# A change to a kernel

A Trainium2 kernel in raw Bass. Each change is traced through the code before it is run; then its result is given, and at the end why.

## The inputs

From the reference program:

~~~python
D_MODEL = 1024
BATCH = 1
SEQ = 256
DEPTH = 1
EPS = 1e-6
CHUNK = 128
SSD_INNER = D_MODEL
SSD_HEADDIM = 64
SSD_HEADS = SSD_INNER // SSD_HEADDIM
SSD_GROUPS = 2
SSD_STATE = 128
SSD_CONV = 4
SSD_CONV_DIM = SSD_INNER + 2 * SSD_GROUPS * SSD_STATE
LRU_WIDTH = D_MODEL
LRU_BLOCKS = 4
LRU_BLOCK = LRU_WIDTH // LRU_BLOCKS
LRU_CONV = 4
LRU_C = 8.0
RET_HEADS = 4
RET_QK_DIM = D_MODEL // (2 * RET_HEADS)
RET_V_DIM = D_MODEL // RET_HEADS
RET_WIDTH = RET_HEADS * RET_V_DIM
ROPE_BASE = 10000.0
FFN_DIM = 3 * D_MODEL
FFN_CONV = 3
N_BRANCHES = 3
IN_SPLITS = (SSD_INNER, SSD_CONV_DIM, SSD_HEADS, LRU_WIDTH, LRU_WIDTH,
             RET_HEADS * RET_QK_DIM, RET_HEADS * RET_QK_DIM, RET_WIDTH, RET_WIDTH,
             N_BRANCHES * D_MODEL)
IN_PROJ_DIM = sum(IN_SPLITS)
DEPTH_2 = 2
CTX_LEN = 256
GRID_W = 64
CONV_W = D_MODEL // 4
CONV_K = 31
MLSTM_DH = 64
MLSTM_W = D_MODEL // 4
MLSTM_HEADS = MLSTM_W // MLSTM_DH
MLSTM_CHUNK = 64
DIFF_DH = 64
Q_BLOCK = 128
def setup_inputs(seed=0):
    out = dict(first_inputs(seed))
    for name, value in second_inputs(seed + 1).items():
        if name != "x":
            out[name + "_2"] = value
    return out
def setup_inputs(seed=0):
    import zlib
    import numpy as np
    out = dict(_drawn_inputs(seed))
    spreads = {}
    factors = {'ssd_conv_b': 3.247,
     'ssd_norm': 4.365,
     'lru_b_a': 8.0,
     'lru_b_i': 8.0,
     'norm_ffn': 3.254,
     'ffn_conv_b': 4.229,
     'norm1_g_2': 5.349,
     'norm2_g_2': 4.538,
     'conv_b_2': 7.593,
     'conv_ln_g_2': 8.0,
     'conv_ln_b_2': 8.0,
     'mlstm_norm_g_2': 8.0,
     'diff_norm_g_2': 7.104,
     'final_g_2': 2.966}
    for name, (base, spread) in spreads.items():
        noise = np.random.default_rng([zlib.crc32(name.encode()), seed]).standard_normal(out[name].shape)
        drawn = base * np.exp(spread * noise) if base else spread * noise
        out[name] = jnp.asarray(drawn.astype(out[name].dtype))
    for name, factor in factors.items():
        out[name] = (out[name] * factor).astype(out[name].dtype)
    return out
~~~

## The kernel

This version passes the check below. Parts that the changes do not touch are left out, as marked.

~~~python
import math
from contextlib import ExitStack
import numpy as np
import concourse.bass as bass
from concourse import mybir
F32 = mybir.dt.float32
F32R = mybir.dt.float32r
U32 = mybir.dt.uint32
ALU = mybir.AluOpType
ACT = mybir.ActivationFunctionType
AX = mybir.AxisListType
P = 128
D = 1024
KT = D // P
T = 256
TT = T // P
# ... lines 17 to 24 left out
ML_H, ML_D = 4, 64
DF_H = 4
CONV_K = 31
PEER_H, TOPK, NK = 8, 16, 128
LAYERS = 2
def small_columns():
    cols = {}
    at = 0
# ... lines 33 to 46 left out
SMALL, N_SMALL = small_columns()
def const_columns():
    cols = {}
    at = 0
# ... lines 51 to 111 left out
        self.tensor, self.size, self.at = tensor, size, 0
    def take(self, *shape):
        n = int(np.prod(shape))
        assert self.at + n <= self.size, (self.at, n, self.size)
        ap = self.tensor[:, self.at:self.at + n]
        self.at += n
        if len(shape) == 2:
            return ap.rearrange("p (a b) -> p a b", b=shape[1])
        if len(shape) == 3:
            return ap.rearrange("p (a b c) -> p a b c", b=shape[1], c=shape[2])
        return ap
def linker(eng, sem):
    n = [0]
    def link(ins):
        n[0] += 1
        ins.then_inc(sem, 1)
        eng.wait_ge(sem, n[0])
    return link
def build(nc, x, smalls, consts, mix_tables, tables, axial, w_in1, w_lru, w_br, w_o1, w_f1, w_f2, ada, w_in2,
          w_out2, w_q2, keys2, peer_u, peer_v, lam, out):
    ctx = ExitStack()
    with ctx:
        def sb(name, shape):
            return ctx.enter_context(nc.sbuf_tensor(name, shape, F32))
        def pair_of(name, shape):
            at = (nc.sbuf_base + 31) // 32 * 32
            return sb(name, shape), nc.alloc_sbuf_tensor_at(name + "_r", shape, F32R, offset=at)
        CS = sb("CS", [P, N_CONST])
        SM = sb("SM", [P, N_SMALL])
        ones = sb("ones", [P, P])
        eps = sb("eps", [P, 8])
        MODS = sb("MODS", [P, LAYERS, 48, 2])
# ... lines 144 to 146 left out
        X = sb("X", [P, KT, 2, T])
        H, H_r = pair_of("H", [P, KT, 2, T])
        n_arena = 36600
        cond = H[:, 2, 0, :].rearrange("p (a b) -> p a b", b=32)
        arena_at = (nc.sbuf_base + 31) // 32 * 32
        arena = sb("arena", [P, n_arena])
        bank = [ctx.enter_context(nc.psum_tensor(f"bank{i}", [P, 512], F32)) for i in range(8)]
# ... lines 154 to 158 left out
        def sm(name):
            o, n = SMALL[name]
            return SM[:, o:o + n]
# ... lines 162 to 164 left out
        ident = cc("ident")
# ... lines 166 to 208 left out
        def col(n, kt, width=P):
# ... lines 210 to 220 left out
        def low(eng, n0, m, a_hi, lows, pre=0):
# ... lines 222 to 263 left out
        class Phase:
            def __init__(self, *names):
                self.names = names
            def __enter__(self):
                self.sems = [nc.alloc_semaphore(n) for n in self.names]
                self.block = nc.Block()
                return (self.block.__enter__(), *self.sems)
            def __exit__(self, *e):
                self.block.__exit__(*e)
                for s in self.sems:
                    nc.gpsimd.sem_clear(s)
                    nc.release_semaphore(s)
# ... lines 276 to 279 left out
        def rms_phase(jobs, parts=None):
            n0 = used[0]
            with Phase("squares", "sums", "roots", "v_chain", "normed", "highs", "first_hi", "first_lo") as (
# ... lines 283 to 321 left out
                def _(dve):
# ... lines 323 to 326 left out
                    for j, (src, dst, gain, shift) in enumerate(jobs):
# ... lines 328 to 332 left out
                        if parts is not None:
                            for kt in range(KT):
                                dve.wait_ge(highs, KT * j + kt + 1)
# ... lines 336 to 341 left out
        A = Space(arena, n_arena)
        with Phase("loaded") as (block, loaded):
            @block.sync
            def _(sp):
                sp.dma_start(X[:, :, 1, :], x[:, :, 1, :]).then_inc(loaded, 16)
# ... lines 347 to 391 left out
        with Phase("tables_in", "by_act", "by_dve", "a_chain", "v_chain", "dt_soft", "a_hi", "p_lo") as (
                block, tables_in, by_act, by_dve, a_chain, v_chain, dt_soft, a_hi, p_lo):
            sems = {"act": by_act, "dve": by_dve}
            @block.sync
            def _(sp):
                for i in range(4):
                    stream(sp, 24 + 4 * i)
                    k = slice(2 * i, 2 * i + 2)
                    sp.dma_start(X[:, k, 0, :], x[:, k, 0, :]).then_inc(tables_in, 16)
# ... lines 401 to 424 left out
            def _(dve):
# ... lines 426 to 428 left out
                dve.tensor_scalar(dtT, bank[0][0:SSD_H, 0:T], sm("dt_bias")[0:SSD_H], None, ALU.add).then_inc(by_dve, 1)
                for b in range(1, 21):
                    _, dst, i = kinds[b]
                    w, bias, nb = (("ssd_conv_w", "ssd_conv_b", 12) if dst is xbc else ("lru_conv_w", "lru_conv_b", 8))
# ... lines 433 to 441 left out
                    ins.then_inc(by_dve, 1)
# ... lines 443 to 447 left out
            def _(act):
                link = linker(act, a_chain)
                for b in range(85):
                    f, dst, i = kinds[b]
                    if b == 5:
                        act.wait_ge(by_dve, 1)
# ... lines 454 to 456 left out
                    if b == 10:
                        act.activation(acsT, acsT, ACT.Ln, bias=1.0).then_inc(dt_soft, 1)
                    if b == 37:
                        for c in range(12):
                            act.wait_ge(by_dve, c + 2)
# ... lines 462 to 468 left out
        A.at = mixer_mark
# ... lines 470 to 477 left out
        with Phase("v_pad", "a_cond", "small_t", "xs_t", "cb_ps", "bc_ps", "y_ps", "yt_ps", "v_small", "v_xs", "v_cb", "v_seg",
# ... lines 479 to 535 left out
            def _(act):
                act.wait_ge(v_pad, 1)
                act.activation(cond[:, :, 0:2], sm("cond").rearrange("p (a b) -> p a b", b=2), ACT.Silu).then_inc(a_cond, 1)
# ... lines 539 to 544 left out
                for t in range(TT):
                    for c in range(2):
                        act.activation(y_tok[:, t, c * 512:(c + 1) * 512], bank[2 * t + c][:, :],
                                       ACT.Copy).then_inc(a_ytok, 1)
# ... lines 549 to 593 left out
        A.at = mixer_mark
        rms_phase([(lambda kt: xbc[:, kt, :], lambda kt: xbc[:, kt, :], column("ssd_norm"), None)])
        A.at = mixer_mark
# ... lines 597 to 600 left out
        with Phase("v_c", "a_lam", "v_r", "a_r", "a_sp", "v_sp", "gates_ps", "a_gates", "a_exp", "v_u2",
# ... lines 602 to 632 left out
            def _(act):
# ... lines 634 to 637 left out
                act.activation(sp_l[:, 0, :], sp_l[:, 0, :], ACT.Ln, bias=1.0).then_inc(a_sp, 1)
                for o in range(LRU_O):
# ... lines 640 to 643 left out
                    act.activation(r_g[:, o, :], bank[o % 4][:, 0:T], ACT.Sigmoid,
                                   bias=sm("lru_b_a")[:, o:o + 1]).then_inc(a_gates, 1)
                    act.activation(i_g[:, o, :], bank[o % 4][:, T:2 * T], ACT.Sigmoid,
                                   bias=sm("lru_b_i")[:, o:o + 1]).then_inc(a_gates, 1)
                act.wait_ge(v_sp, 1)
                act.wait_ge(a_gates, 16)
                for o in range(LRU_O):
                    act.activation(u_t[:, o, :], r_g[:, o, :], ACT.Tanh, scale=sp_l[:, 1, o:o + 1]).then_inc(a_r, 1)
                act.wait_ge(a_r, 8)
                for o in range(LRU_O):
                    act.activation(r_g[:, o, :], r_g[:, o, :], ACT.Exp, scale=sp_l[:, 2, o:o + 1]).then_inc(a_exp, 1)
                for o in range(LRU_O):
                    act.wait_ge(v_u2, o + 1)
                    act.activation(u_t[:, o, :], u_t[:, o, :], ACT.Sqrt).then_inc(a_sqrt, 1)
# ... lines 658 to 690 left out
        A.at = mixer_mark
# ... lines 692 to 699 left out
        with Phase("rot_ps", "v_rot", "rotated", "vt_ps", "a_vt", "sc_ps", "v_sc", "y_ps", "a_y", "a_sq", "norm_ps",
# ... lines 701 to 754 left out
            def _(act):
                for b in range(8):
                    act.wait_ge(vt_ps, b + 1)
                    act.activation(v_tok[:, :, b * P:(b + 1) * P],
                                   bank[2 + b % 2][:, 0:T].rearrange("p (t c) -> p t c", t=TT), ACT.Copy).then_inc(a_vt, 1)
                for h in range(RET_H):
                    act.wait_ge(y_ps, h + 1)
                    act.activation(y_ret[:, 2 * h:2 * h + 2, :],
                                   bank[h % 2][:, :].rearrange("p (t c) -> p t c", t=2), ACT.Copy).then_inc(a_y, 1)
# ... lines 764 to 766 left out
                    act.activation(ysq[:, h % 2, :, :], y_ret[:, 2 * h:2 * h + 2, :], ACT.Square).then_inc(a_sq, 1)
                for h in range(RET_H):
                    act.wait_ge(v_inv, h + 1)
                    act.activation(rs_r[:, h, :], rs_r[:, h, :], ACT.Sqrt).then_inc(a_root, 1)
            @block.vector
            def _(dve):
# ... lines 773 to 791 left out
                for h in range(RET_H):
                    dve.wait_ge(norm_ps, h + 1)
                    link(dve.tensor_scalar(rs_r[:, h, :], bank[4 + h % 2][:, 0:T], 1.0 / T, EPS, ALU.mult, ALU.add))
                    dve.reciprocal(rs_r[:, h, :], rs_r[:, h, :]).then_inc(v_inv, 1)
# ... lines 796 to 805 left out
        with Phase("by_dve", "v_chain") as (block, by_dve, v_chain):
# ... lines 807 to 812 left out
            def _(pe):
                for b in range(24):
                    evac_wait(pe, {"dve": by_dve}, ["dve"] * 24, b, 4)
                    product(pe, n0 + b, bank[b % 4][:, 0:T], lambda kt: branches[b // 8][:, kt, :])
            @block.vector
            def _(dve):
                link = linker(dve, v_chain)
                for b in range(24):
                    br, d = 2 - b // 8, b % 8
                    dve.wait_ge(blocks_done, n0 + b + 1)
                    if b < 8:
                        dve.tensor_tensor(merged[:, d, :], bank[b % 4][:, 0:T], gates[:, br * 8 + d, :],
                                          ALU.mult).then_inc(by_dve, 1)
                    else:
                        dve.tensor_tensor(tm, bank[b % 4][:, 0:T], gates[:, br * 8 + d, :], ALU.mult).then_inc(by_dve, 1)
                        dve.wait_ge(by_dve, b + 1)
                        link(dve.tensor_tensor(merged[:, d, :], merged[:, d, :], tm, ALU.add))
        used[0] += 24
        def residual(n, rhs, gain=None, streams=(1,), kgroups=1):
# ... lines 832 to 834 left out
            with Phase("by_dve") as (block, by_dve):
# ... lines 836 to 839 left out
                def _(pe):
                    for d in range(n):
                        if d >= 4:
                            pe.wait_ge(by_dve, (d - 3) * len(streams))
                        for g in range(kgroups):
                            arrived(pe, n0 + d * kgroups + g)
                            for kt in range(KT):
                                mm = pe.matmul(bank[d % 4][:, 0:width], col(n0 + d * kgroups + g, kt),
                                               rhs(g * KT + kt), start=(g == 0 and kt == 0),
                                               stop=(g == kgroups - 1 and kt == KT - 1))
                            mm.then_inc(blocks_done, 1)
                @block.vector
                def _(dve):
                    for d in range(n):
                        dve.wait_ge(blocks_done, n0 + (d + 1) * kgroups)
                        for j, s in enumerate(streams):
                            ps = bank[d % 4][:, j * T:(j + 1) * T]
                            if gain is None:
                                dve.tensor_tensor(X[:, d, s, :], X[:, d, s, :], ps, ALU.add).then_inc(by_dve, 1)
                            else:
                                dve.scalar_tensor_tensor(X[:, d, s, :], ps, gain(d, s), X[:, d, s, :], ALU.mult,
                                                         ALU.add).then_inc(by_dve, 1)
            used[0] += n * kgroups
        def lambda_init(l):
            return 0.8 - 0.6 * math.exp(-0.3 * l)
        def lambda_of(l):
            return eps[:, 1 + l:2 + l]
# ... lines 867 to 872 stand in the diff
        A.take(FFN_T, T)
        n0 = used[0]
        with Phase("v_conv", "a_gelu", "by_dve", "v_chain", "a_hi", "p_lo", "a_fhi") as (
                block, v_conv, a_gelu, by_dve, v_chain, a_hi, p_lo, a_fhi):
            @block.sync
            def _(sp):
                stream(sp, 48)
            @block.tensor
            def _(pe):
                for b in range(48):
                    if b >= 6:
                        pe.wait_ge(by_dve if b % 2 else v_conv, (b - 6) // 2 + 1)
                    product3(pe, n0, b, p_lo, bank[b % 6][:, 0:T], h_hi, h_lo)
            @block.gpsimd
            def _(pool):
                for b in range(NH, 49):
                    low(pool, n0, b, a_hi, p_lo, pre=NH)
            @block.scalar
            def _(act):
                def keep_high(i):
                    act.wait_ge(by_dve, i + 1)
                    act.activation(f_hi[:, i, :], f[:, i, :], ACT.Copy).then_inc(a_fhi, 1)
                for i in range(FFN_T):
                    if 2 * i + 3 < 49:
                        high(act, n0, 2 * i + 3, a_hi)
# ... lines 898 to 901 left out
                    if 2 * i + 4 < 49:
                        high(act, n0, 2 * i + 4, a_hi)
# ... lines 904 to 906 left out
            def _(dve):
                link = linker(dve, v_chain)
                def up(i):
                    dve.wait_ge(a_gelu, i + 1)
                    dve.wait_ge(blocks_done, n0 + 2 * i + 2)
                    dve.tensor_tensor(f[:, i, :], f[:, i, :], bank[(2 * i + 1) % 6][:, 0:T], ALU.mult).then_inc(by_dve, 1)
                def keep_low(i):
                    dve.wait_ge(a_fhi, i + 1)
                    dve.tensor_tensor(f_lo[:, i, :], f[:, i, :], f_hi[:, i, :].bitcast(F32), ALU.subtract)
                for i in range(FFN_T):
                    y, ps = f[:, i, :], bank[2 * i % 6]
                    w = sm("ffn_conv_w")
                    dve.wait_ge(blocks_done, n0 + 2 * i + 1)
                    link(dve.tensor_scalar(y, ps[:, 0:T], w[:, 48 + i:49 + i], sm("ffn_conv_b")[:, i:i + 1],
# ... lines 921 to 927 left out
                    if 2 <= i < FFN_T - 1:
                        keep_low(i - 2)
                up(FFN_T - 1)
                for i in range(FFN_T - 3, FFN_T):
                    keep_low(i)
# ... lines 933 to 940 stand in the diff
                    sp.dma_start(lamt[:, l, :], lam[l]).then_inc(lam_in, 16)
                stream(sp, 24)
                sp.wait_ge(lam_in, 16 * LAYERS)
            @block.tensor
            def _(pe):
                for b in range(24):
                    d, g = b // 3, b % 3
                    if g == 0 and d >= 4:
                        pe.wait_ge(by_dve, d - 3)
                    if b >= 1:
                        pe.wait_ge(v_lo, b)
                    hi, lo, o = ring_hi[:, b % NH, :], ring_lo[:, (n0 + b) % NS, :], bank[d % 4][:, 0:T]
                    for kt in range(KT):
                        k, c = slice(kt * P, (kt + 1) * P), g * KT + kt
                        pe.matmul(o, hi[:, k], f_hi[:, c, :], start=(c == 0), stop=False)
# ... lines 956 to 961 stand in the diff
                    high(act, n0, b, a_hi)
# ... lines 963 to 971 stand in the diff
                for b in range(1, 5):
                    low(dve, n0, b, a_hi, v_lo, pre=1)
                lp = lamt.rearrange("p l (a b c) -> p (l a) b c", a=2, b=2)
                dve.wait_ge(lam_in, 16 * LAYERS)
                link(dve.tensor_tensor(prod, lp[:, :, 0, :], lp[:, :, 1, :], ALU.mult))
                dve.tensor_reduce(lam2.rearrange("p l a -> p (l a)"), prod, AX.X, ALU.add).then_inc(v_lam, 1)
# ... lines 978 to 989 stand in the diff
                            nl = lambda_of(l)
# ... lines 991 to 997 stand in the diff
            lam_init = lambda_init(l)
            streams = (1,) if last else (0, 1)
            t0 = T if last else 0
            A.at = 0
            mod = MODS[:, l, :, :]
            nlam = lambda_of(l)
            layer_mark = A.at
            A.at = layer_mark
            def norm_jobs(gain, first, ss):
                return [((lambda kt, s=s: X[:, kt, s, :]), (lambda kt, s=s: H[:, kt, s, :]),
                         (lambda kt, s=s: mod[:, gain + kt, s:s + 1]), (lambda kt, s=s: mod[:, first + kt, s:s + 1])) for s in ss]
# ... lines 1009 to 1015 stand in the diff
            u_pad = A.take(2, 2, T + CONV_K - 1)
            u_sig = A.take(2, 2 * T)
            mq, mk, mv, mo = (A.take(2, 2 * T) for _ in range(4))
            dq, dk, dv = (A.take(4, 2 * T) for _ in range(3))
            ig = A.take(2 * T)[0:36]
# ... lines 1021 to 1033 left out
            kinds += [(ACT.Copy, mv, i) for i in range(2)]
            kinds += [(ACT.Copy, m, i) for m in (dv, dq, dk) for i in range(4)]
            kinds += [(ACT.Copy, m, i) for m in (mk, mq) for i in range(2)]
# ... lines 1037 to 1042 left out
            with Phase("by_act", "by_dve", "padded", "tables_in", "v_tap", "a_hi", "v_lo", "a_soft", "v_state", "a_en",
                       "tok_ps", "vt_ps", "a_vt", "rot_ps", "v_rot", "v_chain", "a_chain", "mean_ps", "v_cent", "a_csq",
                       "var_ps", "a_root", "v_norm") as (
                    block, by_act, by_dve, padded, tables_in, v_tap, a_hi, v_lo, a_soft, v_state, a_en, tok_ps, vt_ps,
# ... lines 1047 to 1061 left out
                def _(pe):
# ... lines 1063 to 1084 left out
                    for b in range(25):
                        evac_wait(pe, {"act": by_act, "dve": by_dve}, evac, b, 4)
# ... lines 1087 to 1098 left out
                        if b == 20:
                            pe.wait_ge(v_tap, 2 * CONV_K)
                            for i in range(2):
                                mm = pe.matmul(bank[4][:, t0:], ones[:, :], acc[:, i, t0:], start=(i == 0), stop=(i == 1))
                            mm.then_inc(mean_ps, 1)
                        if b == 22:
                            pe.wait_ge(v_cent, 2)
                            for i in range(2):
                                pe.wait_ge(a_csq, i + 1)
                                mm = pe.matmul(bank[4][:, t0:], ones[:, :], csq[:, i, t0:], start=(i == 0), stop=(i == 1))
# ... lines 1109 to 1112 left out
                def _(act):
                    link = linker(act, a_chain)
                    def keep_values(n):
                        act.wait_ge(vt_ps, n + 1)
                        if n < 2:
                            act.wait_ge(padded, 3)
                            act.activation(v_aug[:, :, 2 * n:2 * n + 2, 0:ML_D],
                                           bank[7][:, :].rearrange("p (t h e) -> p t h e", t=4, h=2), ACT.Copy).then_inc(a_vt, 1)
                        else:
# ... lines 1122 to 1127 stand in the diff
                                           scale=ML_D ** -0.5 if dst is mk else 1.0).then_inc(by_act, 1)
                        if b + NH < 25:
                            high(act, n0, b + NH, a_hi)
                        if b == 0:
                            act.wait_ge(by_dve, 1)
                            link(act.activation(Lt, fg, ACT.Abs))
                            link(act.activation(Lt, Lt, ACT.Exp, scale=-1.0))
                            act.activation(Lt, Lt, ACT.Ln, bias=1.0).then_inc(a_soft, 1)
# ... lines 1136 to 1143 stand in the diff
                                act.activation(csq[:, i, t0:], acc[:, i, t0:], ACT.Square, scale=T ** -0.5).then_inc(a_csq, 1)
                        if b == 23:
                            act.wait_ge(var_ps, 1)
                            act.activation(crs[:, t0:], bank[4][:, t0:], ACT.Sqrt, bias=eps[:, 0:1]).then_inc(a_root, 1)
                    for i in range(2):
                        act.wait_ge(v_norm, i + 1)
                        act.activation(mix[:, i, t0:], acc[:, i, t0:], ACT.Silu, bias=sm(f"ln_b{l}")[:, i:i + 1])
                @block.vector
                def _(dve):
                    link = linker(dve, v_chain)
                    gb = sm(f"gate_b{l}")
                    dve.wait_ge(blocks_done, n0 + 1)
                    dve.tensor_scalar(ig, bank[0][0:36, :], gb[0:36], None, ALU.add)
                    dve.tensor_scalar(fg, bank[0][64:100, :], gb[64:100], None, ALU.add).then_inc(by_dve, 1)
                    low(dve, n0, 3, a_hi, v_lo, pre=NH)
                    dve.wait_ge(a_soft, 1)
                    dve.wait_ge(padded, 1)
                    link(dve.scalar_tensor_tensor(Lt, fg, 0.0, Lt, ALU.min, ALU.subtract))
# ... lines 1162 to 1169 left out
                    link(dve.tensor_tensor(ig, ig, Bt, ALU.subtract))
# ... lines 1171 to 1173 left out
                    for i in range(2):
# ... lines 1175 to 1177 left out
                        dve.tensor_tensor(u_pad[:, i, streams[0]:, CONV_K // 2:CONV_K // 2 + T],
                                          bank[3 - 3 * i][:, t0:].rearrange("p (s t) -> p s t", t=T),
                                          u_sig[:, i, t0:].rearrange("p (s t) -> p s t", t=T), ALU.mult).then_inc(by_dve, 1)
                    low(dve, n0, 6, a_hi, v_lo, pre=NH)
                    dve.wait_ge(by_dve, 3)
                    lows = iter(range(7, 20))
                    w = sm(f"conv_w{l}")
                    for k in range(CONV_K):
                        for i in range(2):
# ... lines 1187 to 1189 left out
                            if k == 0:
                                dve.tensor_scalar(y, src, tap, sm(f"conv_b{l}")[:, i:i + 1], ALU.mult, ALU.add).then_inc(v_tap, 1)
# ... lines 1192 to 1269 left out
            with Phase("bc_ps", "sc_ps", "v_z", "a_w", "v_w", "pv_ps", "v_h", "v_chain", "v_hn", "ht_ps", "v_mean", "a_mean",
# ... lines 1271 to 1363 left out
                def _(act):
# ... lines 1365 to 1370 left out
                    def softmax(n):
# ... lines 1372 to 1374 left out
                        for s in range(2):
                            act.wait_ge(v_max, 2 * n + s + 1)
                            act.activation(E[:, n % 2, s, 0:nk], bank[4 + s][:, 0:nk], ACT.Exp,
                                           bias=stats[:, n % 2, s:s + 1], scale=0.125,
                                           accum_out=stats[:, n % 2, 2 + s:3 + s]).then_inc(a_exp, 1)
                    def keep_weights(n):
# ... lines 1381 to 1384 left out
                        act.activation(pT[:, n % 2, 0:nk], bank[6][:, 0:nk], ACT.Copy).then_inc(a_pt, 1)
# ... lines 1386 to 1409 left out
                    act.activation(ms, ms, ACT.Sqrt).then_inc(a_mean, 1)
# ... lines 1411 to 1414 left out
                def _(dve):
# ... lines 1416 to 1522 left out
                    dve.reciprocal(ms, ms).then_inc(v_mean, 1)
                    dve.wait_ge(a_mean, 1)
                    dve.tensor_tensor(hv, hv, mv_.unsqueeze(2).to_broadcast([P, 4 * tall, ML_D]), ALU.mult).then_inc(v_hn, 1)
# ... lines 1526 to 1538 left out
            for s in streams:
# ... lines 1540 to 1547 left out
                W_hi, W_lo = (nc.alloc_sbuf_tensor_at(f"w_{part}{l}{s}", [P, 4, T], F32R,
                                                      offset=arena_at + 4 * (A.at + i * 4 * T))
# ... lines 1550 to 1563 left out
                found = [work.take(3, PEER_H * TOPK) for _ in range(TT)]
# ... lines 1565 to 1569 left out
                wts = SM[:, 0:T]
                n0 = used[0]
                u0, v0 = 8, 8 + NK
                C0, QUADS = 48, T // 4
# ... lines 1574 to 1578 left out
                with Phase("keys_in", "by_q", "s_ps", "a_s", "v_read", "v_diff", "a_e", "v_found", "t_ps", "a_t",
# ... lines 1580 to 1592 left out
                    def _(pool):
                        def low(m, it=None):
                            pool.wait_ge(a_hi, turns(it, m + 1 - NH))
                            slot = (n0 + m) % NS
                            pool.tensor_tensor(ring_lo[:, slot, :], ring[:, slot, :], ring_hi[:, m % NH, :].bitcast(F32),
                                               ALU.subtract).then_inc(p_lo, 1)
# ... lines 1599 to 1604 left out
                    def _(pe):
                        def parts_of(m, o):
                            hi, lo = ring_hi[:, m % NH, :], ring_lo[:, (n0 + m) % NS, :]
                            for kt in range(KT):
# ... lines 1609 to 1611 left out
                                mm = pe.matmul(o, lo[:, k], x_hi_[:, kt, :], start=False, stop=(kt == KT - 1))
# ... lines 1613 to 1622 left out
                        def up(c, it=None):
                            if it is None and c >= C0:
                                pe.wait_ge(v_ulo, c - C0 + 1)
# ... lines 1626 to 1628 left out
                                pe.wait_ge(by_q, c + 5)
                            else:
                                pe.wait_ge(a_gelu, turns(it, c - 3))
                            parts_of(u0 + c, bank[4 + c % 4][:, 0:T])
                        def turn_found(n):
                            pe.wait_ge(v_found, n + 1)
# ... lines 1635 to 1644 stand in the diff
                                mm = pe.matmul(bank[q % 4][:, u * P:(u + 1) * P], hotA[:, q % 2, u, :], hotB[:, q % 2, u, :],
                                               start=True, stop=True)
                            mm.then_inc(g_ps, 1)
                        def down(c, it=None):
                            m = v0 + c
                            pe.wait_ge(v_lo, turns(it, c + 1))
# ... lines 1651 to 1654 left out
                            for t in range(TT):
# ... lines 1656 to 1711 left out
                    def _(act):
                        def high(m, it=None):
# ... lines 1714 to 1716 left out
                            act.activation(ring_hi[:, m % NH, :], ring[:, (n0 + m) % NS, :], ACT.Copy).then_inc(a_hi, 1)
# ... lines 1718 to 1722 left out
                        def keep_scores(n):
                            for b in range(4):
                                act.wait_ge(s_ps, 2 * n + b % 2 + 1)
                                act.activation(SC[n][:, 8 * (b % 2) + b // 2:8 * (b % 2) + 8:2, :],
                                               bank[b][:, :].rearrange("p (h n) -> p h n", h=4), ACT.Copy).then_inc(a_s, 1)
                        def softmax(n):
                            act.wait_ge(v_diff, n + 1)
                            act.activation(top[n], top[n], ACT.Exp).then_inc(a_e, 1)
# ... lines 1731 to 1738 stand in the diff
                            high(b + NH)
                        gelu(0)
                        keep_scores(0)
                        gelu(1)
                        gelu(2)
                        keep_scores(1)
# ... lines 1745 to 1754 left out
                        for c in range(40, C0):
                            gelu(c)
                        keep_found(1)
                        def gelu_late(c):
                            t = 4 * built(c)
                            act.wait_ge(blocks_done, n0 + u0 + c + 1)
                            if c >= C0 + 4:
                                act.wait_ge(v_late, c - C0 - 3)
# ... lines 1763 to 1767 left out
                        def keep_rest(q):
                            act.wait_ge(v_g, q + 1)
                            f = first_row[q]
                            act.activation(S[:, f:, 4 * q:4 * q + 4],
                                           bank[q % 4][:, :].rearrange("p (t k) -> p k t", t=4)[:, f:, :],
                                           ACT.Copy).then_inc(a_rest, 1)
                        def weights(c, it=None):
# ... lines 1775 to 1777 left out
                            act.activation(W_hi[:, c % 4, :], w, ACT.Copy).then_inc(a_whi, 1)
# ... lines 1779 to 1787 left out
                        act.wait_ge(v_late, NK - C0)
                        def early_act(k):
                            if ahead and k < KT:
                                act.activation(S[:, k, :], X[:, k, e, :], ACT.Square, scale=D ** -0.5).then_inc(e_sq, 1)
                            if ahead and k == 14:
                                act.wait_ge(e_sum, 1)
                                act.activation(S[:, KT, :], bank[4][:, 0:T], ACT.Sqrt, bias=eps[:, 0:1]).then_inc(e_root, 1)
                            if ahead and 15 <= k < 19:
                                for kt in (2 * k - 30, 2 * k - 29):
                                    act.wait_ge(e_norm, kt + 1)
                                    act.activation(H_r[:, kt, 1 - e, :], H[:, kt, e, :], ACT.Identity,
                                                   bias=mod[:, 24 + kt, e:e + 1]).then_inc(e_high, 1)
# ... lines 1800 to 1818 left out
                    def _(dve):
# ... lines 1820 to 1842 left out
                        for n in range(TT):
# ... lines 1844 to 1861 left out
                            dve.tensor_tensor(t, t, zsum[:, 1, :].unsqueeze(2).to_broadcast([P, PEER_H, TOPK]),
                                              ALU.subtract).then_inc(v_diff, 1)
# ... lines 1864 to 1873 left out
                        def hit_keys(q):
# ... lines 1875 to 1877 left out
                            dve.tensor_tensor(hotB[:, q % 2, :, :], cc("iota").unsqueeze(1).to_broadcast([P, 4, P]),
                                              cols_[:, r].unsqueeze(2).to_broadcast([P, 4, P]), ALU.is_equal).then_inc(v_col, 1)
                        def weigh_keys(q):
# ... lines 1881 to 1884 left out
                            dve.tensor_tensor(hotB[:, q % 2, :, :], hotB[:, q % 2, :, :],
                                              wts[:, r].unsqueeze(2).to_broadcast([P, 4, P]), ALU.mult).then_inc(v_hot, 1)
# ... lines 1887 to 1898 left out
                        def low_up(c):
                            m = u0 + c
                            dve.wait_ge(a_hi, m + 1 - NH)
                            slot = (n0 + m) % NS
                            dve.tensor_tensor(ring_lo[:, slot, :], ring[:, slot, :], ring_hi[:, m % NH, :].bitcast(F32),
                                              ALU.subtract).then_inc(v_ulo, 1)
                        def split(c, it=None):
# ... lines 1906 to 1909 left out
                            dve.tensor_tensor(W_lo[:, c % 4, :], w, W_hi[:, c % 4, :].bitcast(F32),
                                              ALU.subtract).then_inc(v_w, 1)
                        def low(c, it=None):
                            m = v0 + c
                            dve.wait_ge(a_hi, turns(it, m + 1 - NH))
# ... lines 1915 to 1926 stand in the diff
                                gate(q)
                                if q + 2 < QUADS:
                                    hit_keys(q + 2)
                            if c + 2 < NK:
                                low_up(c + 2)
# ... lines 1932 to 1934 left out
                            if c > C0:
# ... lines 1936 to 1941 left out
                        def early_dve(k):
                            if ahead and k == 13:
                                dve.wait_ge(e_root, 1)
                                early_link(dve.reciprocal(S[:, KT, :], S[:, KT, :]))
                            if ahead and 14 <= k < 18:
                                for kt in (2 * k - 28, 2 * k - 27):
                                    dve.scalar_tensor_tensor(H[:, kt, e, :], X[:, kt, e, :], mod[:, 32 + kt, e:e + 1],
                                                             S[:, KT, :], ALU.mult, ALU.mult).then_inc(e_norm, 1)
                            if ahead and k >= 16:
                                kt = k - 16
                                dve.wait_ge(e_high, kt + 1)
                                dve.scalar_tensor_tensor(H_r[:, kt, e, :], H[:, kt, e, :], mod[:, 24 + kt, e:e + 1],
                                                         H_r[:, kt, 1 - e, :].bitcast(F32), ALU.add, ALU.subtract)
# ... lines 1955 to 1975 left out
                with Phase("a_y", "t_ps", "v_x", "first_hi", "first_lo") as (block, a_y, t_ps, v_x, first_hi, first_lo):
# ... lines 1977 to 1980 left out
                    def _(act):
                        for c in range(2):
                            for t in range(TT):
                                act.activation(y_tok[:, t, c * 512:(c + 1) * 512], bank[2 * t + c][:, :],
                                               ACT.Copy).then_inc(a_y, 1)
# ... lines 1986 to 2001 left out
                    def _(dve):
                        for b in range(8):
                            dve.wait_ge(t_ps, b + 1)
                            dve.scalar_tensor_tensor(X[:, b, s, :], bank[4 + b % 4][:, 0:T], mod[:, 40 + b, s:s + 1],
                                                     X[:, b, s, :], ALU.mult, ALU.add).then_inc(v_x, 1)
        A.at = 0
        rms_phase([(xl, hl, column("final_g"), None)])
        with Phase("stored") as (block, stored):
            @block.sync
            def _(sp):
                sp.dma_start(out, H[:, :, 1, :]).then_inc(stored, 16)
# ... lines 2013 to 2023 left out
def lay_out(i):
    z = np.zeros
    sm = z((P, N_SMALL), np.float32)
# ... lines 2027 to 2110 left out
~~~

## The check

Each version is built for the chip and then run in the instruction-level simulator with its race detector on. The run must end, and the outputs must be finite and agree with the reference within bounds. A version can fail by a data race, a semaphore race, a deadlock, NaN or inf, wrong values, a read of memory that it has not written, or a refusal by the build. The simulator fills memory that was never written with NaN and refuses most reads of bytes that still belong to an earlier tile.

## Change 1, to the kernel above

~~~diff
--- before.py
+++ after.py
@@ -867,6 +867,8 @@
         residual(8, lambda kt: merged[:, kt, :])
         A.at = 0
         rms_phase([(xl, hl, column("norm_ffn"), None)], lambda j, kt: (h_hi(kt), h_lo(kt)))
+        c_hi = nc.alloc_sbuf_tensor_at("context_high", [P, KT, 2, T], F32R, offset=arena_at)
+        A.at = KT * 2 * T
         f_lo = nc.alloc_sbuf_tensor_at("f_low", [P, FFN_T, T], F32R, offset=arena_at + 4 * A.at)
         f = A.take(FFN_T, T)
         f_hi = nc.alloc_sbuf_tensor_at("f_high", [P, FFN_T, T], F32R, offset=arena_at + 4 * A.at)
@@ -933,8 +935,9 @@
         used[0] += 48
         n0 = used[0]
         lam2, prod, lamt = A.take(LAYERS, 2), A.take(2 * LAYERS, 64), A.take(LAYERS, 256)
-        with Phase("by_dve", "lam_in", "v_chain", "v_lam", "a_lam", "a_hi", "v_lo") as (
-                block, by_dve, lam_in, v_chain, v_lam, a_lam, a_hi, v_lo):
+        c_sq, c_rs = A.take(KT, T), A.take(T)
+        with Phase("by_dve", "lam_in", "v_chain", "v_lam", "a_lam", "a_hi", "v_lo", "sq_c", "sum_c", "root_c", "norm_c", "high_c") as (
+                block, by_dve, lam_in, v_chain, v_lam, a_lam, a_hi, v_lo, sq_c, sum_c, root_c, norm_c, high_c):
             @block.sync
             def _(sp):
                 for l in range(LAYERS):
@@ -956,6 +959,12 @@
                         pe.matmul(o, hi[:, k], f_lo[:, c, :], start=False, stop=False)
                         mm = pe.matmul(o, lo[:, k], f_hi[:, c, :], start=False, stop=(c == 3 * KT - 1))
                     mm.then_inc(blocks_done, 1)
+                    if 5 <= b < 9:
+                        for k in (2 * b - 10, 2 * b - 9):
+                            pe.wait_ge(sq_c, k + 1)
+                            mm = pe.matmul(bank[4][:, 0:T], ones[:, :], c_sq[:, k, :], start=(k == 0), stop=(k == KT - 1))
+                        if b == 8:
+                            mm.then_inc(sum_c, 1)
             @block.scalar
             def _(act):
                 for b in range(1, 24):
@@ -963,9 +972,33 @@
                     if b == 5:
                         act.wait_ge(v_lam, 1)
                         act.activation(lam2, lam2, ACT.Exp).then_inc(a_lam, 1)
+                    if 1 <= b < 5:
+                        for k in (2 * b - 2, 2 * b - 1):
+                            act.activation(c_sq[:, k, :], X[:, k, 0, :], ACT.Square, scale=D ** -0.5).then_inc(sq_c, 1)
+                    if b == 11:
+                        act.wait_ge(sum_c, 1)
+                        act.activation(c_rs, bank[4][:, 0:T], ACT.Sqrt, bias=eps[:, 0:1]).then_inc(root_c, 1)
+                    if 17 <= b < 21:
+                        for k in (2 * b - 34, 2 * b - 33):
+                            act.wait_ge(norm_c, k + 1)
+                            act.activation(c_hi[:, k, 0, :], H[:, k, 0, :], ACT.Identity,
+                                           bias=MODS[:, 0, k, 0:1]).then_inc(high_c, 1)
             @block.vector
             def _(dve):
                 link = linker(dve, v_chain)
+                def context(b):
+                    if b == 14:
+                        dve.wait_ge(root_c, 1)
+                        link(dve.reciprocal(c_rs, c_rs))
+                    if 15 <= b < 19:
+                        for k in (2 * b - 30, 2 * b - 29):
+                            dve.scalar_tensor_tensor(H[:, k, 0, :], X[:, k, 0, :], MODS[:, 0, 8 + k, 0:1], c_rs,
+                                                     ALU.mult, ALU.mult).then_inc(norm_c, 1)
+                    if 20 <= b < 24:
+                        for k in (2 * b - 40, 2 * b - 39):
+                            dve.wait_ge(high_c, k + 1)
+                            dve.scalar_tensor_tensor(H_r[:, k, 0, :], H[:, k, 0, :], MODS[:, 0, k, 0:1],
+                                                     c_hi[:, k, 0, :].bitcast(F32), ALU.add, ALU.subtract)
                 def add(d):
                     dve.wait_ge(blocks_done, n0 + 3 * d + 3)
                     dve.tensor_tensor(X[:, d, 1, :], X[:, d, 1, :], bank[d % 4][:, 0:T], ALU.add).then_inc(by_dve, 1)
@@ -978,12 +1011,14 @@
                 for l in range(LAYERS):
                     for first, name in ((8, "norm1"), (32, "norm2")):
                         g = MODS[:, l, first:first + 8, :]
-                        dve.scalar_tensor_tensor(g, g, 1.0, sm(f"{name}{l}").unsqueeze(2).to_broadcast([P, 8, 2]),
-                                                 ALU.add, ALU.mult)
+                        gain = dve.scalar_tensor_tensor(g, g, 1.0, sm(f"{name}{l}").unsqueeze(2).to_broadcast([P, 8, 2]),
+                                                        ALU.add, ALU.mult)
+                link(gain)
                 for d in range(8):
                     add(d)
                     for b in range(3 * d + 5, min(3 * d + 8, 24)):
                         low(dve, n0, b, a_hi, v_lo, pre=1)
+                        context(b)
                     if d == 1:
                         dve.wait_ge(a_lam, 1)
                         for l in range(LAYERS):
@@ -991,7 +1026,7 @@
                             link(dve.tensor_tensor(nl, lam2[:, l, 1:2], lam2[:, l, 0:1], ALU.subtract))
                             link(dve.tensor_scalar(nl, nl, -lambda_init(l), None, ALU.add))
         used[0] += 24
-        A.at = 0
+        A.at = KT * 2 * T
         rms_phase([(xl, xl, column("norm_final"), None)])
         for l in range(LAYERS):
             last = l == LAYERS - 1
@@ -1009,7 +1044,8 @@
             A.at = (A.at + 7) // 8 * 8
             XH = nc.alloc_sbuf_tensor_at(f"h_high{l}", [P, KT, 2, T], F32R, offset=arena_at + 4 * A.at)
             XW = A.take(KT * 2 * T)
-            rms_phase(norm_jobs(8, 0, (0, 1)), lambda j, kt: (XH[:, kt, j, :], H_r[:, kt, j, :]))
+            todo = (0, 1) if l else (1,)
+            rms_phase(norm_jobs(8, 0, todo), lambda j, kt: (XH[:, kt, todo[j], :], H_r[:, kt, todo[j], :]))
             MT = A.take(N_MIX)
             mix = A.take(8, 2 * T)
             mix_mark = A.at
@@ -1122,6 +1158,8 @@
                             act.activation(dv_tok[:, :, (n - 2) * P:(n - 1) * P],
                                            bank[7][:, :].rearrange("p (t c) -> p t c", t=4), ACT.Copy).then_inc(a_vt, 1)
                     for b, (f, dst, i) in enumerate(kinds):
+                        if 9 <= b < 15:
+                            keep_values(b - 9)
                         if evac[b] == "act":
                             act.wait_ge(blocks_done, n0 + b + 1)
                             act.activation(dst[:, i, first_of(b):], bank[b % 4][:, first_of(b):], f,
@@ -1136,8 +1174,6 @@
                         if b == 4:
                             act.wait_ge(v_state, 1)
                             act.activation(En, En, ACT.Exp, scale=-1.0).then_inc(a_en, 1)
-                        if 9 <= b < 15:
-                            keep_values(b - 9)
                         if b == 21:
                             for i in range(2):
                                 act.wait_ge(v_cent, i + 1)
@@ -1635,10 +1671,12 @@
                             if n:
                                 pe.wait_ge(a_t, n)
                             for i in range(3):
-                                mm = pe.transpose(bank[0][:, i * P:(i + 1) * P], found[n][:, i, :], ident)
+                                mm = pe.transpose(bank[3][:, i * P:(i + 1) * P], found[n][:, i, :], ident)
                             mm.then_inc(t_ps, 1)
                         def build(q):
                             pe.wait_ge(v_hot, q + 1)
+                            if q == 3:
+                                pe.wait_ge(a_t, TT)
                             if q >= 4:
                                 pe.wait_ge(a_rest, q - 3)
                             for u in range(4):
@@ -1731,8 +1769,8 @@
                         def keep_found(n):
                             act.wait_ge(t_ps, n + 1)
                             act.activation(R[:, :, n * P:(n + 1) * P],
-                                           bank[0][:, 0:256].rearrange("p (a b) -> p a b", a=2), ACT.Copy)
-                            act.activation(wts[:, n * P:(n + 1) * P], bank[0][:, 256:384], ACT.Copy).then_inc(a_t, 1)
+                                           bank[3][:, 0:256].rearrange("p (a b) -> p a b", a=2), ACT.Copy)
+                            act.activation(wts[:, n * P:(n + 1) * P], bank[3][:, 256:384], ACT.Copy).then_inc(a_t, 1)
                         for b in range(8):
                             act.wait_ge(blocks_done, n0 + b + 1)
                             act.activation(qT[:, b, :], bank[4 + b % 4][:, 0:T], ACT.Copy).then_inc(by_q, 1)
@@ -1915,12 +1953,13 @@
                             slot = (n0 + m) % NS
                             dve.tensor_tensor(ring_lo[:, slot, :], ring[:, slot, :], ring_hi[:, m % NH, :].bitcast(F32),
                                               ALU.subtract).then_inc(v_lo, 1)
-                        low_up(C0)
-                        dve.wait_ge(a_t, TT)
+                        dve.wait_ge(a_t, 1)
                         for q in range(2):
                             hit_keys(q)
                             weigh_keys(q)
+                        low_up(C0)
                         low_up(C0 + 1)
+                        dve.wait_ge(a_t, TT)
                         for c in range(C0, NK):
                             quads = quads_at(c)
                             for q in quads:
~~~

### Trace

**Step 1, the hunks.**
- H1: `c_hi` (F32R, [P,8,2,256]) at arena word 0; `A.at` = 4096 before `f_lo`, `f`, `f_hi`.
- H2: `c_sq`, `c_rs` taken; five semaphores added (`sq_c`, `sum_c`, `root_c`, `norm_c`, `high_c`).
- H3: PE sums `c_sq` into bank 4 after blocks 5..8.
- H4: ACT squares at b=1..4, root at 11, highs at 17..20. DVE `context`: 14, 15..18, 20..23.
- H5: `link(gain)`; `context(b)` after each `low`.
- H6: `A.at` = 4096 before the `norm_final` phase.
- H7: layer 0 normalises stream 1 only (`todo`).
- H8: `keep_values(b - 9)` moves ahead of the evacuation of block b.
- H9: found transposes move from bank 0 to bank 3; `build(3)` waits `a_t` ≥ 2.
- H10: DVE waits `a_t` ≥ 1, runs `hit_keys`/`weigh_keys` for q=0,1, then both `low_up`s, then waits `a_t` ≥ 2.

**Step 2, arena space and life of `c_hi` (H1, H2, H6).** The FFN has 24 tiles (the down projection runs 3*KT slices), so each f buffer is 6144 words. The sum is 4096 + 2×6144 + 4 + 256 + 512 + 2048 + 256 = 19460 words, under 36600. `norm_final` scratch starts at word 4096, and its job reads and writes `xl` only. In layer 0, `A.at = 0` leads to `XH` at `arena_at` with the same shape and dtype, so `XH[:, k, 0, :]` is `c_hi[:, k, 0, :]` byte for byte. `A.take(KT * 2 * T)` then covers it before the next rms scratch is taken.

**Step 3, are the MODS gains ready?** `context(15)` reads `MODS[:, 0, 8 + k, 0:1]`, written in this same phase. VectorE pages warn that a same-engine read after write is unsafe without a semaphore. The write for l=0 `norm1` is the first of four; `link(gain)` waits on the fourth. The queue is strict FIFO and the held point is completion of a later instruction, so the first write is covered. ACT's bias, rows 0..7, lies outside rows 8..15 and 32..39, which DVE changes.

**Step 4, the sum on PE and bank 4.** Down-projection outputs use `bank[d % 4]`, banks 0..3; bank 4 is new here and its last reader was the previous phase. Block 5 handles k=0,1, block 8 handles k=6,7; `start=(k == 0)` clears only bank 4. Each matmul waits `sq_c` ≥ k+1. Only k=7 raises `sum_c`, and the Trainium skill's TensorE page says matmuls complete in program order, so `sum_c` = 1 covers all eight. ACT reads bank 4 only after it.

**Step 5, can the added waits form a cycle?** The FFN loop's `range(NH, 49)` beside `high(act, n0, 2 * i + 3, a_hi)` gives NH = 3.
- First trips: ACT does high 1 and 2 with squares 0..3; high(3) needs at most block 0, high(4) block 1. The squares wait for nothing new. PE block 5 needs `v_lo` ≥ 5, from DVE after `add(0)` (blocks 0..2).
- ACT at b=11: high(11) needs block 8, then `sum_c`, which PE raises straight after block 8 using squares issued by ACT at b ≤ 4.
- DVE at d=3: low(14), then `root_c`, raised at ACT b=11. low(15), then norms 0,1; low(16), norms 2,3.
- ACT b=17 waits `norm_c` 1,2; b=18 waits 3,4. DVE low(18) needs high(18), issued after ACT's b=17 work, already fed. low(20) needs high(20), after ACT b=19 with `norm_c` 5,6, given by `context(17)`. low(21) needs `norm_c` 8, given by `context(18)`.
- Last: `context(23)` handles k=6,7 and waits `high_c` 7,8 from ACT b=20. d=6 has range(23, 24), so 23 is reached.

No cycle.

**Step 6, RAW and overwrite in `H`.** `H_r[:, k, 0, :]` overwrites `H[:, k, 0, :]`, which DVE wrote and ACT reads. DVE waits `high_c` ≥ k+1; ACT raised it after `norm_c` ≥ k+1 and after its read, so both hazards close. `c_rs`: ACT to DVE by `root_c`, reciprocal by `link`. The down projection reads only `f_hi`, `f_lo` and the ring, not `H`. The definitions of `h_hi`/`h_lo` are left out; their use is in the FFN up phase, which has ended.

**Step 7, is stream 0 of layer 0 equal to what the removed job made?** Job (0) used gain row 8+kt, shift row kt, mean of squares with eps, high part rounded, low = value + shift − high. The new code does the same with scale D^-0.5 on squares, matching the printed `early_act`. `X[:, :, 0, :]` is not changed by `residual(streams=(1,))` or by `xl` work. With l=0, `todo` = (1,) and j=0 maps to `XH[:, kt, 1, :]` and `H_r[:, kt, 1, :]`; `highs` counts 1..8 hold with one job.

**Step 8, `keep_values` (H8).** Could ACT wait on `vt_ps` for something it has not yet enabled? Among the 25 entries mv is at 5,6 and dv at 7..10, followed by dq, dk, mk, mq: value n comes from block 5+n, and ACT reaches keep n at b=9+n. By then ACT has evacuated its blocks up to b−1 and issued highs up to b+2. PE can therefore run products through b+2, as evacuation waits reach only b−2. A transpose of value n placed anywhere up to PE's block b+2 is reachable; bank 7 reuse needs only keep n−1. `padded` comes from elsewhere. The PE transpose lines are left out, so a placement at b+3 or later cannot be excluded; this is the main unseen line.

**Step 9, bank 3 against scores (H9).** Bank 3 is read last by `keep_scores(1)`. `turn_found(0)` waits only `v_found` ≥ 1. Is that after the read? In the printed ACT order `keep_scores(1)` precedes any visible place for `softmax(0)`, and the exponentials feed the found weights. ACT is FIFO, so bank 3 is drained before `a_e` is. The DVE lines between `v_diff` and `v_found` are left out. Query and up blocks use banks 4..7. `turn_found(1)` waits `a_t` ≥ 1.

**Step 10, builds and early hits (H9, H10).** q=0,1 read columns 0..7 of `R` and `wts`; `keep_found(0)` writes 0..127, and its increment stands on the second, later activation. `keep_found(1)` writes 128..255, disjoint. Builds 0..2 go to banks 0..2; build 3 waits `a_t` ≥ 2 before bank 3. Earlier `v_hot` followed `a_t` ≥ 2, so PE already issues `turn_found(1)` before `build(0)`; the new wait cannot block its own producer. `low_up(C0)` now sits behind `a_t` ≥ 1, which needs only up blocks below C0, whose lows are not made by `low_up`. Before `hit_keys(2)` and later ones stands `a_t` ≥ 2.

**Step 11, weighing.** No printed line yields a race, a cycle or a missing write. The riskiest new access is DVE's in-place `H_r[:, k, 0, :]` write over `H`, closed by `dve.wait_ge(high_c, k + 1)`. A deadlock at the moved `keep_values` remains the likeliest alternative, resting on unseen placement. The forecast is a pass.

Verdict before the run: it passes the check (chance of passing: 80 in 100).

### Result

The version read memory that it had not written, or went out of bounds.

~~~text
RuntimeError: Attempt to read data for sbuf tensor h_high0_8541 (id: 22) accessed memory that's potentially conflicting with
  - context_high_5632 (line 870, 
~~~

## Trying a fix

The message, cut after `line 870,`, refuses a read through `h_high0` whose bytes still belong to `context_high`, the tensor created at line 870. ACT writes `c_hi[:, k, 0, :]` through that handle. H7 then makes `todo` equal `(1,)` in layer 0, so `rms_phase` writes only stream 1 of `XH`. Stream 0 is read through `XH` although that tensor never wrote it. Step 2 correctly finds the addresses equal, since `A.at` is 0, but equal bytes do not carry ownership between separate allocations. The repair must read through the handle that wrote. Using `c_hi` as layer 0's `XH` does this without a copy. Its shape, dtype and offset match. The printed `H_r` low parts already keep one handle, and layer 1 writes both streams.

~~~diff
--- before.py
+++ after.py
@@ -1043,5 +1043,5 @@
                          (lambda kt, s=s: mod[:, gain + kt, s:s + 1]), (lambda kt, s=s: mod[:, first + kt, s:s + 1])) for s in ss]
             A.at = (A.at + 7) // 8 * 8
-            XH = nc.alloc_sbuf_tensor_at(f"h_high{l}", [P, KT, 2, T], F32R, offset=arena_at + 4 * A.at)
+            XH = nc.alloc_sbuf_tensor_at(f"h_high{l}", [P, KT, 2, T], F32R, offset=arena_at + 4 * A.at) if l else c_hi
             XW = A.take(KT * 2 * T)
             todo = (0, 1) if l else (1,)
~~~

Stream 0 is now written and read through `c_hi`, and layer 0's norm writes stream 1 through it too, so the refused read has its writer's handle. `A.take(KT * 2 * T)` still reserves the same 4096 words, and layer 1 keeps its own tensor. Semaphores and counts are unchanged. The remaining risk is a fault the first one hid, likely at the moved `keep_values` or the bank 3 transposes, whose neighbouring lines are partly left out. A pass is likely. Chance of passing: 84 in 100.

The patched version passed the check.

The run confirms that layer 0 is accepted once its `XH` is `c_hi`; the patched version was not run on a chip. The same instructions touch the same bytes as before, so the patch gives the simulator one owner and changes nothing that a chip would do. It adds no wait and gives up no part of the change. The printed lines show no second place to mend. The moved `keep_values` was not tested alone. The instruction that reads stream 0 through `XH` is in left-out lines, and the cut message names no stream; that the refused read is of stream 0 follows from the `todo` line and from the patch passing.

## Why change 1 failed

The rule that decides the case is the stated check, which "refuses most reads of bytes that still belong to an earlier tile". Before the change, layer 0's rms phase wrote both streams through `XH`, so its reads had a writer under their own handle. On a chip the bytes would be the intended ones, since operands are start addresses and steps, and the writing phase ends before the read: only the checker objects.

The trace in hindsight. Step 2 found the addresses equal and took that as closing the question. The open question was who writes `XH[:, k, 0, :]` through the handle that later reads it, and the printed `todo` line answers it for layer 0. Step 7 repeated the gap: it checked the formula and the `highs` counts for the missing job, but not the handle under which its result is read. Step 11 carried the gap into the verdict: its sentence that no printed line yields a missing write is false for stream 0 under layer 0's own `XH` handle.

Step 9 is loose: it infers that `bank[3]` is drained before the found transposes from the order of printed ACT lines, while the lines between `v_diff` and `v_found` are not printed. The patched version keeps that move, the `keep_values` move and the `high_c` handshake, and passed the simulator.

To carry over. When a change computes part of a buffer early through a second `alloc_sbuf_tensor_at` at the same offset and drops the original writes, check that each later read goes through the tensor that last wrote those bytes; matching addresses and values do not satisfy this checker.
